# A change to a kernel

A Trainium2 kernel in Tile for eight cores. Each change is traced through the code before it is run; then its result is given, and at the end why.

## The inputs

From the reference program:

~~~python
D_MODEL = 1024
BATCH = 1
SEQ = 512
DEPTH = 2
H_ATTN = 8
D_ATTN = 64
ATTN_QK = H_ATTN * 2 * D_ATTN
ATTN_V = H_ATTN * 2 * D_ATTN
Q_BLOCK = 128
N_BUCKETS = 32
MAX_DISTANCE = 128
H_MLSTM = 4
DK_MLSTM = 128
DV_MLSTM = 256
MLSTM_QK = H_MLSTM * DK_MLSTM
MLSTM_V = H_MLSTM * DV_MLSTM
N_MLSTM_GATES = 4
CONV_WIDTH = 3
MLSTM_CHUNK = 64
D_FF = ((8 * D_MODEL // 3 + 255) // 256) * 256
EPS = 1e-6
SPLIT_SIZES = (ATTN_QK, ATTN_QK, ATTN_V, MLSTM_QK, MLSTM_QK, MLSTM_V, MLSTM_V,
               N_MLSTM_GATES * H_MLSTM, D_MODEL, D_MODEL)
D_IN = 2 * ATTN_QK + ATTN_V + 2 * MLSTM_QK + 2 * MLSTM_V + N_MLSTM_GATES * H_MLSTM + 2 * D_MODEL
kernel_name = 'hybrid_diffattn_mlstm_encoder'
_drawn_inputs = setup_float32
def setup_float32(seed: int = 0) -> dict:
    key = jax.random.key(0)
    ks = jax.random.split(key, 24)
    nrm = jax.random.normal
    D = D_MODEL
    def gain(k, n):
        return 1.0 + 0.05 * nrm(k, (DEPTH, n), jnp.float32)
    ib = 0.1 * nrm(ks[13], (DEPTH, 2, H_MLSTM), jnp.float32)
    fb = jnp.linspace(3.0, 6.0, H_MLSTM, dtype=jnp.float32) + 0.1 * nrm(ks[14], (DEPTH, 2, H_MLSTM), jnp.float32)
    return {
        'x': nrm(ks[0], (BATCH, SEQ, D), jnp.float32),
        'rel_bias': 0.5 * nrm(ks[1], (N_BUCKETS, H_ATTN), jnp.float32),
        'ln_mix_pre': gain(ks[2], D),
        'ln_mix_post': gain(ks[3], D),
        'ln_ffn_pre': gain(ks[4], D),
        'ln_ffn_post': gain(ks[5], D),
        'w_in': nrm(ks[6], (DEPTH, D, D_IN), jnp.float32) * D ** -0.5,
        'lambda_q1': 0.1 * nrm(ks[7], (DEPTH, D_ATTN), jnp.float32),
        'lambda_k1': 0.1 * nrm(ks[8], (DEPTH, D_ATTN), jnp.float32),
        'lambda_q2': 0.1 * nrm(ks[9], (DEPTH, D_ATTN), jnp.float32),
        'lambda_k2': 0.1 * nrm(ks[10], (DEPTH, D_ATTN), jnp.float32),
        'attn_subln': gain(ks[11], 2 * D_ATTN),
        'mlstm_conv': nrm(ks[12], (DEPTH, CONV_WIDTH, 2 * MLSTM_QK), jnp.float32) * CONV_WIDTH ** -0.5,
        'mlstm_gate_bias': jnp.concatenate([ib, fb], axis=1),
        'mlstm_norm': gain(ks[15], MLSTM_V),
        'w_branch_attn': nrm(ks[16], (DEPTH, ATTN_V, D), jnp.float32) * ATTN_V ** -0.5,
        'w_branch_mlstm': nrm(ks[17], (DEPTH, MLSTM_V, D), jnp.float32) * MLSTM_V ** -0.5,
        'w_out': nrm(ks[18], (DEPTH, D, D), jnp.float32) * D ** -0.5,
        'w_gate_up': nrm(ks[19], (DEPTH, D, 2 * D_FF), jnp.float32) * D ** -0.5,
        'w_down': nrm(ks[20], (DEPTH, D_FF, D), jnp.float32) * D_FF ** -0.5,
    }
def setup_float32(seed=0):
    import zlib
    import numpy as np
    out = dict(_drawn_inputs(seed))
    spreads = {}
    factors = {'lambda_q2': 3.392}
    for name, (base, spread) in spreads.items():
        noise = np.random.default_rng([zlib.crc32(name.encode()), seed]).standard_normal(out[name].shape)
        drawn = base * np.exp(spread * noise) if base else spread * noise
        out[name] = __import__('jax').numpy.asarray(drawn.astype(out[name].dtype))
    for name, factor in factors.items():
        out[name] = (out[name] * factor).astype(out[name].dtype)
    return out
def setup_inputs():
    return {k: jnp.asarray(v).astype(jnp.bfloat16) for k, v in setup_float32(0).items()}
~~~

## The kernel

This version passes the check below. Parts that the changes do not touch are left out, as marked.

~~~python
import math
from contextlib import nullcontext
import numpy as np
import ml_dtypes
import concourse.bass as bass
from concourse import mybir
BF = mybir.dt.bfloat16
F32 = mybir.dt.float32
I32 = mybir.dt.int32
ALU = mybir.AluOpType
ACT = mybir.ActivationFunctionType
CORES = ("core_a", "core_b", "hbm")
GROUPS = [list(range(8))]
DEPTH = 2
NH = 2
HT = 256
TOK = 32
EPS = 1e-6
def input_shard_spec():
    return {
        "rel_bias": (None, CORES),
        "w_branch_attn": (None, None, CORES),
        "w_branch_mlstm": (None, None, CORES),
        "w_out": (None, CORES, None),
        "w_down": (None, CORES, None),
        "mlstm_norm": (None, CORES),
        "mlstm_gate_bias": (None, None, ("core_a", "core_b")),
    }
def _bucket_onehot():
    rel = np.arange(1024) - 511
    n = np.abs(rel)
    thr = np.array([1, 2, 3, 4, 5, 6, 7, 8, 12, 16, 23, 32, 46, 64, 91])
    b = np.searchsorted(thr, n, side="right") + np.where(rel > 0, 16, 0)
    oh = np.zeros((32, 1024), np.float32)
    oh[b, np.arange(1024)] = 8.0
    return oh
def kernel(tc, ins, outs):
# ... lines 38 to 48 left out
    bf_tab[:, 2] = np.where(i >= j, 0.0, 1.0e4)
    bf_tab[:, 3] = np.where(i <= j, 0.0, 1.0e4)
    c_bf = nc.inline_tensor(bf_tab.astype(ml_dtypes.bfloat16), name="c_bf")
    c_oh = nc.inline_tensor(_bucket_onehot().astype(ml_dtypes.bfloat16), name="c_oh")
    f_tab = np.zeros((128, 6, 128), np.float32)
    f_tab[:, 0] = np.eye(128)
    f_tab[:, 1] = (j <= i).astype(np.float32)
    f_tab[:, 2] = (j >= i).astype(np.float32)
    f_tab[:, 3] = 1.0
    f_tab[0, 4] = 1.0
    f_tab[32, 5] = 1.0
    c_f = nc.inline_tensor(f_tab, name="c_f")
    brow_d = nc.dram_tensor("brow_scratch", [1, 1024], BF)
    ET = mybir.EngineType
# ... lines 63 to 71 left out
    ):
        xr = ap_.tile([64, 1024], BF, name="xr")
        for hf in range(NH):
            nc.sync.dma_start(out=xr[hf * 32 : hf * 32 + 32, :], in_=ins["x"][0, bass.ds(pid_s * TOK + hf * HT, TOK), :])
        LN = ("ln_mix_pre", "ln_mix_post", "ln_ffn_pre", "ln_ffn_post")
        vec0_r = cp.tile([16, 128], BF, name="vec0_r")
        vecs_r = cp.tile([64, 128], BF, name="vecs_r")
        cbf = cp.tile([128, 4, 128], BF, name="cbf")
        nc.scalar.dma_start(out=cbf[:], in_=c_bf[:, :, :])
        nc.scalar.dma_start(out=vec0_r[:], in_=ins[LN[0]][:, :].rearrange("l (k p) -> (l k) p", p=128))
        IDB = cbf[:, 0, :]
        JB = cbf[:, 1, :]
        maskt = cbf[:, 2:4, :]
        def win(l, c0, idx=None):
            idx = pid_s if idx is None else idx
            return ins["w_in"][l, :, bass.ds(idx * 128 + c0, 128)].rearrange("(k p) c -> p k c", p=128)
        def alloc_in(l):
            w = {}
            for nm in ("aq", "ak", "mq", "mk"):
                w[nm] = wp.tile([128, 8, 128], BF, name=f"w_{nm}{l}", tag=f"w_{nm}")
            w["tok"] = wp.tile([128, 8, 388], BF, name=f"w_tok{l}", tag="w_tok")
            w["g16"] = wp.tile([128, 8, 16], BF, name=f"w_g16{l}", tag="w_g16")
            return w
        def load_tok(l, w):
            q = nc.sync
            q.dma_start(out=w["g16"][:], in_=ins["w_in"][l, :, 6144:6160].rearrange("(k p) c -> p k c", p=128))
            q.dma_start(out=w["tok"][:, :, 0:128], in_=win(l, 2048))
            q.dma_start(out=w["tok"][:, :, 128:256], in_=win(l, 4096))
            q.dma_start(out=w["tok"][:, :, 256:384], in_=win(l, 5120))
        def fix_gates(w):
            nc.vector.tensor_copy(
                w["tok"][:, :, 384:388].unsqueeze(3),
                w["g16"][:].rearrange("p k (g h) -> p k g h", h=4)[:, :, :, bass.ds(hd_v, 1)],
            )
        def load_qk(l, w, names):
            src = {"aq": win(l, 0), "ak": win(l, 1024), "mq": win(l, 3072, hd), "mk": win(l, 3584, hd)}
            for nm in names:
                nc.sync.dma_start(out=w[nm][:], in_=src[nm])
        def alloc_mix(l, w):
            for nm in ("ga", "gm", "bra", "brm"):
                w[nm] = wp.tile([128, 8, 128], BF, name=f"w_{nm}{l}", tag=f"w_{nm}")
            w["out"] = wp.tile([128, 1024], BF, name=f"w_out{l}", tag="w_out")
        def load_mix(l, w, names):
            src = {
                "ga": win(l, 6160), "gm": win(l, 7184),
                "bra": ins["w_branch_attn"][l].rearrange("(k p) c -> p k c", p=128),
                "brm": ins["w_branch_mlstm"][l].rearrange("(k p) c -> p k c", p=128),
                "out": ins["w_out"][l],
            }
            for nm in names:
                nc.sync.dma_start(out=w[nm][:], in_=src[nm])
        def alloc_ffn(l, w):
            w["gu"] = wp.tile([128, 8, 704], BF, name=f"w_gu{l}", tag="w_gu")
            w["dn"] = wp.tile([128, 3, 1024], BF, name=f"w_dn{l}", tag="w_dn")
        def load_ffn(l, w):
            q = nc.sync
            q.dma_start(out=w["gu"][:, :, 0:352], in_=ins["w_gate_up"][l, :, bass.ds(pid_s * 352, 352)].rearrange("(k p) c -> p k c", p=128))
            q.dma_start(out=w["gu"][:, :, 352:704], in_=ins["w_gate_up"][l, :, bass.ds(pid_s * 352 + 2816, 352)].rearrange("(k p) c -> p k c", p=128))
            q.dma_start(out=w["dn"][:, 0:2, :], in_=ins["w_down"][l, 0:256, :].rearrange("(k p) c -> p k c", p=128))
            q.dma_start(out=w["dn"][0:96, 2, :], in_=ins["w_down"][l, 256:352, :])
        def holds(w, names, src):
            for nm in names:
                if nm == "out":
                    spots = [w[nm][0:1, 0:1]]
                else:
                    at = {"tok": (0, 128, 256), "gu": (0, 352)}.get(nm, (0,))
                    spots = [w[nm][0:1, 0, c : c + 1] for c in at]
                    if nm == "dn":
                        spots.append(w[nm][0:1, 2, 0:1])
                for spot in spots:
                    nc.gpsimd.tensor_copy(spot, src)
        W = [alloc_in(0), alloc_in(1) if False else None]
        load_tok(0, W[0])
        for n_, nm in enumerate(LN[1:]):
# ... lines 146 to 151 left out
        gbr = cp.tile([1, DEPTH * 4], BF, name="gbr")
        nc.scalar.dma_start(out=gbr[:], in_=ins["mlstm_gate_bias"][:, :, :].rearrange("l g o -> o (l g)"))
        rb = cp.tile([32, 1], BF, name="rb")
        nc.scalar.dma_start(out=rb[:], in_=ins["rel_bias"][:, :])
        onehot = cp.tile([32, 1024], BF, name="onehot")
        nc.scalar.dma_start(out=onehot[:], in_=c_oh[:, :])
        cf = cp.tile([128, 6, 128], F32, name="cf")
        nc.scalar.dma_start(out=cf[:], in_=c_f[:, :, :])
        ident = cf[:, 0, :]
        ones_f = cf[:, 3, :]
        lamr = cp.tile([1, 4, DEPTH * 64], BF, name="lamr")
        for n_, nm in enumerate(("lambda_q1", "lambda_k1", "lambda_q2", "lambda_k2")):
            nc.scalar.dma_start(out=lamr[:, n_, :], in_=ins[nm][:, :].rearrange("(o l) d -> o (l d)", o=1))
        ones_b = cp.tile([128, 128], BF, name="ones_b")
        nc.vector.memset(ones_b[:], 1.0)
        mean_b = cp.tile([128, 128], BF, name="mean_b")
        nc.vector.memset(mean_b[:], 1.0 / 1024)
        onesc = cp.tile([128, 1], F32, name="onesc")
        nc.vector.memset(onesc[:], 1.0)
        onesr = cp.tile([1, 128], F32, name="onesr")
        nc.vector.memset(onesr[:], 1.0)
        epsr = cp.tile([1, TOK], F32, name="epsr")
        nc.vector.memset(epsr[:], EPS)
        xT = [ap_.tile([128, 8, TOK], F32, name=f"xT{hf}") for hf in range(NH)]
        vec0 = cp.tile([128, 16], F32, name="vec0")
        vecs = cp.tile([128, 64], F32, name="vecs")
        def gvec(nm, l):
            n_ = LN.index(nm)
            return vec0[:, l * 8 : l * 8 + 8] if n_ == 0 else vecs[:, (2 * n_ - 2 + l) * 8 : (2 * n_ - 2 + l) * 8 + 8]
        def rsqrt_of(dst, m, n, tag):
            P = dst.shape[0]
            y = wk.tile([P, n], F32, name=f"rs_y{tag}")
            t = wk.tile([P, n], F32, name=f"rs_t{tag}")
            nc.vector.tensor_scalar(y[:].bitcast(I32), m.bitcast(I32), -0.5, float(0x5F3759DF), op0=ALU.mult, op1=ALU.add)
            for it in range(2):
                o = dst if it == 1 else y[:]
                nc.vector.tensor_tensor(t[:], y[:], y[:], op=ALU.mult)
                nc.vector.scalar_tensor_tensor(t[:], t[:], -0.5, m, op0=ALU.mult, op1=ALU.mult)
                nc.vector.scalar_tensor_tensor(o, t[:], 1.5, y[:], op0=ALU.add, op1=ALU.mult)
        def rsqrt(dst, src, scale, n, tag):
            m = wk.tile([dst.shape[0], n], F32, name=f"rs_m{tag}")
            nc.vector.tensor_scalar(m[:], src, scale, EPS, op0=ALU.mult, op1=ALU.add)
            rsqrt_of(dst, m[:], n, tag)
        def bc_t(ap2):
            return ap2.unsqueeze(2).to_broadcast([128, 8, TOK])
        def bc_k(ap2):
            return ap2.unsqueeze(1).to_broadcast([128, 8, TOK])
        def normed(src3, g, dst):
            sq = wk.tile([128, 8, TOK], BF, name="nsq")
            nc.vector.tensor_tensor(sq[:], src3, src3, op=ALU.mult)
            ps = pav.tile([128, TOK], F32, name="av")
            nc.tensor.matmul(ps[:], onesr[:], epsr[:], start=True, stop=False)
            for k in range(8):
                nc.tensor.matmul(ps[:], mean_b[:], sq[:, k, :], start=False, stop=(k == 7))
            t = wk.tile([128, 8, TOK], F32, name="pn")
            nc.vector.tensor_tensor(t[:], src3, bc_t(g), op=ALU.mult)
            r = wk.tile([128, TOK], F32, name="nr")
            rsqrt_of(r[:], ps[:], TOK, "n")
            nc.vector.tensor_tensor(dst, t[:], bc_k(r[:]), op=ALU.mult)
        def post_norm(yT, hf, g):
            t = wk.tile([128, 8, TOK], F32, name="pn2")
            normed(yT[:], g, t[:])
            nc.vector.tensor_tensor(xT[hf][:], xT[hf][:], t[:], op=ALU.add)
        def pre_norm(hf, g):
            ho = wk.tile([128, TOK, 8], BF, name="hown")
            normed(xT[hf][:], g, ho[:].rearrange("p t k -> p k t"))
            return ho
        def gather_start(*pairs):
            with tc.collective(replica_groups=GROUPS, shared_outs=[d for d, _ in pairs], sems=len(pairs)) as cc:
                waits = []
                for (d, x), recv in zip(pairs, cc.sems):
                    inc = cc.remote_dma_broadcast_einops(d, x, remote_sem=recv, repeat="R p f -> S p R f")
                    waits.append((cc, recv, inc, d))
            def wait():
                for cc, recv, inc, d in waits:
                    cc.wait_inc(recv, inc, acquire=[d])
            return wait
        def gather_h(hf, ho, name):
            t = ap_.tile([128, 8, TOK, 8], BF, name=name, tag=f"hG{hf}")
            return t, gather_start((t[:].rearrange("p r t k -> p r (t k)"), ho[:].rearrange("p t k -> p (t k)")))
        def rs_start(dst, src, hf):
            with tc.collective(
                replica_groups=GROUPS, shared_outs=[dst], shared_ins=[src], sems=1, stream=f"rs{hf}"
            ) as cc:
                (recv,) = cc.sems
                inc = cc.remote_dma_broadcast_einops(
                    dst, src.rearrange("p m (s t) -> p m s t", s=8), remote_sem=recv,
                    reduce="R p m S t -> S p m t", op=ALU.add,
                )
            return lambda: cc.wait_inc(recv, inc, acquire=[dst], acquire_for_writing=[src])
        def flat(t):
            return t[:].rearrange("p r t k -> p (r t) k")
# ... lines 244 to 246 left out
        with tc.manual_schedule(**ordered):
            v0ps = psc.tile([128, 16], BF, name="s")
            xtp = psc.tile([128, 8, 64], BF, name="s")
# ... lines 250 to 262 left out
            wait1()
            rest = ("aq", "ak", "brm", "bra", "ga", "gm", "out", "gu", "dn")
            holds(W[0], rest, cur[1][0:1, 0, 0, 0:1])
            load_qk(0, W[0], ("aq", "ak"))
            fix_gates(W[0])
            vps = psc.tile([128, 64], BF, name="s")
            nc.tensor.transpose(vps[:], vecs_r[:], IDB[0:64, 0:64])
            nc.vector.tensor_copy(vecs[:], vps[:])
        zi = cp.tile([128, 4, 33], F32, name="zi")
        nc.vector.memset(zi[:], 0.0)
        ex = cp.tile([128, 2, 4], F32, name="ex")
        nc.vector.memset(ex[:], 0.0)
        M = cp.tile([33, 512], F32, name="M")
        nc.vector.memset(M[:], 0.0)
        vM = cp.tile([128, 4, 129], BF, name="vM")
        nc.vector.memset(vM[:, :, 128:129], 1.0)
        raws = []
        for nm in ("mqp", "mkp"):
            t = cp.tile([128, 514], BF, name=nm)
# ... lines 282 to 284 left out
        def inproj(l):
            w = W[l]
            a = dict(
                qT=ap_.tile([128, 512], BF, name="qT"), kT=ap_.tile([128, 512], BF, name="kT"),
                vA=ap_.tile([128, 4, 128], BF, name="vA"), sgo=ap_.tile([128, 4, 128], BF, name="sgo"),
                G=ap_.tile([128, 4, 4], F32, name="G"),
                tga=ap_.tile([128, 512], BF, name="tga"), tgm=ap_.tile([128, 512], BF, name="tgm"),
            )
            def copy(hf, dst, src):
                if hf == 0:
                    nc.scalar.activation(dst, src, ACT.Copy)
                else:
                    nc.vector.tensor_copy(dst, src)
            def projT(nm, hf):
                ps = pp.tile([128, HT], F32, name="pp")
                for k in range(8):
                    nc.tensor.matmul(ps[:], w[nm][:, k, :], flat(cur[hf])[:, :, k], start=(k == 0), stop=(k == 7))
                return ps
            def tok(b):
                hf, b2 = divmod(b, 2)
                ps = pp.tile([128, 388], F32, name="pp")
                for k in range(8):
                    lhs = flat(cur[hf])[:, b2 * 128 : b2 * 128 + 128, k]
                    nc.tensor.matmul(ps[:], lhs, w["tok"][:, k, :], start=(k == 0), stop=(k == 7))
# ... lines 309 to 316 left out
                nc.scalar.activation(a["vA"][:, b, :], ps[:, 0:128], ACT.Copy)
            def raw(n_, hf):
                copy(hf, raws[n_][:, 1 + hf * HT : 1 + (hf + 1) * HT], projT(("mq", "mk")[n_], hf)[:])
            def aq(hf):
                copy(hf, a["qT"][:, hf * HT : (hf + 1) * HT], projT("aq", hf)[:])
            def ak(hf):
                nc.scalar.activation(a["kT"][:, hf * HT : (hf + 1) * HT], projT("ak", hf)[:], ACT.Copy)
            def gates():
                G = a["G"]
                fab = wk.tile([128, 4, 2], F32, name="fab")
                lf = wk.tile([128, 2, 4], F32, name="lf")
                nc.vector.tensor_scalar(fab[:], G[:, :, 2:4], -1.0, None, op0=ALU.mult)
                nc.vector.tensor_tensor(fab[:], fab[:], G[:, :, 2:4], op=ALU.max)
                warm = wk.tile([128, 1], F32, name="warm")
                nc.scalar.activation(warm[:], onesc[:], ACT.Ln)
                nc.scalar.activation(fab[:], fab[:], ACT.Exp, scale=-1.0)
                nc.scalar.activation(fab[:], fab[:], ACT.Ln, bias=1.0)
                nc.scalar.activation(warm[:], onesc[:], ACT.Tanh)
                nc.vector.scalar_tensor_tensor(
                    lf[:].rearrange("p d b -> p b d"), G[:, :, 2:4], 0.0, fab[:], op0=ALU.min, op1=ALU.subtract
                )
                zero = zi[:, 0, 1:2].to_broadcast([128, 3])
                nc.vector.tensor_tensor_scan(ex[:, 0, 1:4], zero, lf[:, 0, 0:3], 0.0, op0=ALU.add, op1=ALU.add)
                nc.vector.tensor_tensor_scan(ex[:, 1, 2::-1], zero, lf[:, 1, 3:0:-1], 0.0, op0=ALU.add, op1=ALU.add)
                a["lf"] = lf
            def gates2():
                F = pav.tile([128, 2, 4], F32, name="av")
                for d in range(2):
                    nc.tensor.matmul(F[:, d, :], cf[:, 1 + d, :], a["lf"][:, d, :], start=True, stop=False)
                    nc.tensor.matmul(F[:, d, :], ones_f, ex[:, d, :], start=False, stop=True)
                a_c = ap_.tile([128, 2, 4], F32, name="a_c")
                Fs = ap_.tile([128, 2, 4], F32, name="Fs")
                nc.vector.tensor_copy(Fs[:], F[:])
                nc.vector.tensor_tensor(a_c[:], a["G"][:, :, 0:2].rearrange("p b d -> p d b"), Fs[:], op=ALU.subtract)
                nc.vector.tensor_copy(zi[:, :, 0:33:32], a_c[:].rearrange("p d b -> p b d"))
                ar = pp.tile([33, 512], F32, name="pp")
                for b in range(4):
                    nc.tensor.transpose(ar[:, b * 128 : (b + 1) * 128], zi[:, b, :], ident)
                a.update(a_c=a_c, Fs=Fs, ar=ar)
            a.update(gates2=gates2, projT=projT, tok=tok, raw=raw, aq=aq, ak=ak, gates=gates)
            return a
        with tc.manual_schedule(**ordered):
            convd = cp.tile([128, DEPTH, 6, 128], BF, name="convd")
# ... lines 360 to 363 left out
            mnorm = cp.tile([128, DEPTH], F32, name="mnorm")
            nc.vector.tensor_scalar(mnorm[:], vecs[:, 60:62], 0.5, None, op0=ALU.mult)
            subln = cp.tile([128, DEPTH], F32, name="subln")
            for l in range(DEPTH):
                li = 0.8 - 0.6 * math.exp(-0.3 * l)
                nc.vector.tensor_scalar(subln[:, l : l + 1], vecs[:, 62 + l : 63 + l], 1.0 - li, None, op0=ALU.mult)
            A = inproj(0)
            A["tok"](0)
            A["tok"](1)
            brow = cp.tile([1, 1024], BF, name="brow")
            for n_ in range(2):
                bps = psc.tile([1, 512], F32, name="s")
                nc.tensor.matmul(bps[:], rb[:], onehot[:, n_ * 512 : (n_ + 1) * 512], start=True, stop=True)
                nc.scalar.activation(brow[:, n_ * 512 : (n_ + 1) * 512], bps[:], ACT.Copy)
            nc.sync.dma_start(out=brow_d[:, :], in_=brow[:])
            tflip = cp.tile([128, 896], BF, name="tflip")
            nc.sync.dma_start(out=tflip[:], in_=bass.AP(tensor=brow_d, offset=0, ap=[[1, 128], [1, 896]]))
            load_mix(0, W[0], ("brm", "bra", "ga", "gm", "out"))
            load_ffn(0, W[0])
            A["raw"](0, 0)
            A["raw"](1, 0)
            A["aq"](0)
            A["ak"](0)
            lamp = cp.tile([1, 2, DEPTH, 64], F32, name="lamp")
# ... lines 388 to 391 left out
            lams = cp.tile([1, 2 * DEPTH], F32, name="lams")
            nc.vector.tensor_reduce(lams[:], lamp[:].rearrange("o n l d -> o (n l) d"), axis=mybir.AxisListType.X, op=ALU.add)
            lame = cp.tile([1, 2 * DEPTH], F32, name="lame")
            nc.scalar.activation(lame[:], lams[:], ACT.Exp)
            lamd = cp.tile([1, DEPTH], F32, name="lamd")
            nc.vector.tensor_tensor(lamd[:], lame[:, DEPTH : 2 * DEPTH], lame[:, 0:DEPTH], op=ALU.subtract)
            lps = pav.tile([128, DEPTH], F32, name="av")
            nc.tensor.matmul(lps[:], ones_f[0:1, :], lamd[:], start=True, stop=True)
            nlam = cp.tile([128, DEPTH], F32, name="nlam")
# ... lines 401 to 406 left out
            tbias = cp.tile([128, 896], BF, name="tbias")
            for n_ in range(2):
                bps2 = psc.tile([128, 448], F32, name="s")
                nc.tensor.matmul(bps2[:], JB, tflip[:, n_ * 448 : (n_ + 1) * 448], start=True, stop=True)
                nc.vector.tensor_copy(tbias[:, n_ * 448 : (n_ + 1) * 448], bps2[:])
            A["raw"](0, 1)
            A["raw"](1, 1)
            A["gates2"]()
            A["aq"](1)
            A["ak"](1)
        for l in range(DEPTH):
            w = W[l]
# ... lines 419 to 422 left out
            P, NMX, SM, O, OSS = {}, {}, {}, {}, {}
            def att_mm(qb, pool, name):
                NMX[qb] = []
                for c in range(2):
                    s = pool.tile([128, 512], F32, name=name)
                    nc.tensor.matmul(
                        s[:], qT[c * 64 : c * 64 + 64, qb * 128 : (qb + 1) * 128], kT[c * 64 : c * 64 + 64, :],
                        start=True, stop=True,
                    )
                    NMX[qb].append(s)
            def att_max(qb):
                P[qb] = ap_.tile([128, 2, 512], BF, name=f"p{qb}")
                SM[qb] = wk.tile([128, 2], F32, name="smx")
                nmx = wk.tile([128, 2], F32, name="nmx")
                for c in range(2):
                    sb_ = wk.tile([128, 512], F32, name="sb")
                    nc.vector.tensor_tensor_reduce(
                        out=sb_[:], in0=NMX[qb][c][:], in1=tbias[:, 384 - 128 * qb : 896 - 128 * qb], scale=-0.125,
                        scalar=1e30, op0=ALU.add, op1=ALU.min, accum_out=nmx[:, c : c + 1],
                    )
                    nc.scalar.activation(
                        P[qb][:, c, :], sb_[:], ACT.Exp, scale=-1.0, bias=nmx[:, c : c + 1],
                        accum_out=SM[qb][:, c : c + 1],
                    )
            def att_s(qb):
                att_mm(qb, psc, "s")
                att_max(qb)
            def att_t(qb):
                p, sm = P[qb], SM[qb]
                rr = wk.tile([128, 2], F32, name="rr")
                cc_ = wk.tile([128, 1], F32, name="ccf")
                dg = wk.tile([128, 128], BF, name="dgl")
                nc.vector.reciprocal(rr[:], sm[:])
                nc.vector.scalar_tensor_tensor(
                    cc_[:], rr[:, 1:2], nlam[:, l : l + 1], sm[:, 0:1], op0=ALU.mult, op1=ALU.mult
                )
                nc.vector.tensor_scalar(dg[:], IDB, cc_[:], None, op0=ALU.mult)
                tp = psc.tile([128, 4, 128], F32, name="s")
                for kb in range(4):
                    ks = slice(kb * 128, (kb + 1) * 128)
                    nc.tensor.matmul(tp[:, kb, :], p[:, 0, ks], IDB, start=True, stop=False)
                    nc.tensor.matmul(tp[:, kb, :], p[:, 1, ks], dg[:], start=False, stop=True)
                paT = wk.tile([128, 4, 128], BF, name="paT")
                nc.scalar.activation(paT[:], tp[:], ACT.Copy)
                O[qb] = (paT, rr)
            def att_v(qb):
                paT, rr = O[qb]
                o = pav.tile([128, 128], F32, name="av")
                for kb in range(4):
                    nc.tensor.matmul(o[:], paT[:, kb, :], vA[:, kb, :], start=(kb == 0), stop=(kb == 3))
                oj = wk.tile([128, 128], BF, name="oj")
                if qb % 2 == 0:
                    OSS[qb // 2] = wk.tile([128, 2], F32, name="oss")
                nc.scalar.activation(
                    oj[:], o[:], ACT.Square, scale=rr[:, 0:1], accum_out=OSS[qb // 2][:, qb % 2 : qb % 2 + 1]
                )
                O[qb] = (o, rr)
            aG = [ap_.tile([128, 8, HT], BF, name=f"aG{hf}") for hf in range(NH)]
            def att_piece(hf):
                ors = wk.tile([128, 2], F32, name="ors")
                rsqrt(ors[:], OSS[hf][:], 1.0 / 128, 2, "o")
                tp2 = pp.tile([128, 2, 128], BF, name="pp")
                for b2 in range(2):
                    o, rr = O[hf * 2 + b2]
                    an = wk.tile([128, 128], BF, name="an")
                    nc.vector.tensor_scalar(an[:], o[:], rr[:, 0:1], ors[:, b2 : b2 + 1], op0=ALU.mult, op1=ALU.mult)
                    nc.tensor.transpose(tp2[:, b2, :], an[:], IDB)
                aT = wk.tile([128, HT], BF, name="aT")
                nc.scalar.activation(
                    aT[:], tp2[:].rearrange("p a b -> p (a b)"), ACT.Copy, scale=subln[:, l : l + 1]
                )
                return aG[hf][:], aT[:]
            order = tc.manual_schedule(**ordered)
            order.__enter__()
            qm = ap_.tile([128, 512], BF, name="qm")
            km = ap_.tile([128, 512], BF, name="km")
            cs, ths = [], []
            for n_ in range(2):
                c = psc.tile([128, 512], F32, name="s")
                for t in range(3):
                    nc.tensor.matmul(
                        c[:], convd[:, l, n_ * 3 + t, :], raws[n_][:, t : t + 512], start=(t == 0), stop=(t == 2)
                    )
                th = wk.tile([128, 512], BF, name="convt")
                nc.scalar.activation(th[:], c[:], ACT.Tanh, scale=0.5)
                cs.append(c)
                ths.append(th)
# ... lines 510 to 518 left out
            for d in range(2):
                ps = pp.tile([128, 512], F32, name="pp")
                nc.tensor.matmul(ps[:], cf[32 * d : 32 * d + 1, 3, :], M[32 * d : 32 * d + 1, :], start=True, stop=True)
                mb.append(ps)
                ps = pav.tile([128, 4, 128], F32, name="av")
# ... lines 524 to 531 left out
            S = {}
            def scores(jb):
                S[jb] = psc.tile([128, 512], F32, name="s")
                nc.tensor.matmul(S[jb][:], km[:, jb * 128 : (jb + 1) * 128], qm[:], start=True, stop=True)
            ws = [[None] * 4 for _ in range(2)]
            fl = ap_.tile([128, 2, 4], F32, name="fl")
            def weights(jb):
                for d in range(2):
                    wt = wk.tile([128, 512], F32, name="wt")
# ... lines 541 to 546 left out
                    wst = ap_.tile([128, 512], BF, name=f"ws{d}{jb}")
# ... lines 548 to 556 left out
            cps = pp.tile([128, 4, 33], F32, name="pp")
# ... lines 558 to 566 left out
            hm = ap_.tile([128, 4, 128], BF, name="hm")
            hss = ap_.tile([128, 4], F32, name="hss")
            for ib in range(4):
                if ib == 2:
                    att_mm(1, psc, "s")
                av = pav.tile([128, 2, 129], F32, name="av")
                isl = slice(ib * 128, ib * 128 + 128)
                for d in range(2):
                    js = list(range(0, ib + 1)) if d == 0 else list(range(ib, 4))
# ... lines 576 to 579 left out
                den = wk.tile([128, 2], F32, name="den")
                dcol = av[:, :, 128:129].rearrange("p a b -> p (a b)")
                nc.vector.scalar_tensor_tensor(den[:], dcol, -1.0, fl[:, :, ib], op0=ALU.mult, op1=ALU.max)
                nc.vector.tensor_tensor(den[:], den[:], dcol, op=ALU.max)
                nc.vector.reciprocal(den[:], den[:])
                ht = wk.tile([128, 128], F32, name="htmp")
                hu = wk.tile([128, 128], F32, name="htmp2")
                nc.scalar.activation(ht[:], av[:, 0, 0:128], ACT.Copy, scale=den[:, 0:1])
                nc.vector.scalar_tensor_tensor(
                    hu[:], av[:, 1, 0:128], den[:, 1:2], ht[:], op0=ALU.mult, op1=ALU.add
                )
                hj = wk.tile([128, 128], BF, name="oj")
                nc.scalar.activation(hj[:], hu[:], ACT.Square, accum_out=hss[:, ib : ib + 1])
                nc.vector.scalar_tensor_tensor(hm[:, ib, :], sgo[:, ib, :], 1.0, hu[:], op0=ALU.add, op1=ALU.mult)
            ssG = ap_.tile([128, 8, 4], F32, name="ssG")
            wait_ss = gather_start((ssG[:], hss[:]))
            def gates_out(hf):
                sl = slice(hf * HT, (hf + 1) * HT)
                nc.scalar.activation(tga[:, sl], projT("ga", hf)[:], ACT.Tanh, scale=0.5)
                nc.scalar.activation(tgm[:, sl], projT("gm", hf)[:], ACT.Tanh, scale=0.5)
# ... lines 600 to 606 left out
            pair = wk.tile([128, 4], F32, name="pair")
            ssp = wk.tile([128, 2, 4], F32, name="ssp")
            nc.vector.tensor_copy(ssp[:], ssG[:, bass.ds(hd_v * 2, 2), :])
            nc.vector.tensor_tensor(pair[:], ssp[:, 0, :], ssp[:, 1, :], op=ALU.add)
            hrs = wk.tile([128, 4], F32, name="hrs")
            rsqrt(hrs[:], pair[:], 1.0 / 256, 4, "h")
            mG = ap_.tile([128, 8, 512], BF, name="mG")
            hn = wk.tile([128, 4, 128], BF, name="hn")
            for b in range(4):
                nc.vector.tensor_scalar(hn[:, b, :], hm[:, b, :], hrs[:, b : b + 1], None, op0=ALU.mult)
            att_v(1)
            att_mm(3, psc, "s")
            tp2 = pp.tile([128, 4, 128], BF, name="pp")
            for b in range(4):
                nc.tensor.transpose(tp2[:, b, :], hn[:, b, :], IDB)
            mT = wk.tile([128, 512], BF, name="mT")
            nc.scalar.activation(mT[:], tp2[:].rearrange("p a b -> p (a b)"), ACT.Copy, scale=mnorm[:, l : l + 1])
            wait = gather_start(att_piece(0), (mG[:], mT[:]))
            att_max(3)
            if l == 0:
                gates_out(0)
            att_t(2)
            att_t(3)
            att_v(2)
            att_v(3)
            gates_out(1)
            piece = att_piece(1)
            wait()
            wait = gather_start(piece)
            def evac_part(dst, ps, m2, act_only=False):
                if act_only or m2 % 2 == 0:
                    nc.scalar.activation(dst, ps, ACT.Copy, scale=0.5)
                else:
                    nc.vector.tensor_scalar(dst, ps, 0.5, None, op0=ALU.mult)
            def mix_out(hf):
                sl = slice(hf * HT, (hf + 1) * HT)
                pm_ = pp.tile([128, HT], F32, name="pp")
                for k in range(8):
                    nc.tensor.matmul(pm_[:], w["brm"][:, k, :], mG[:, k, sl], start=(k == 0), stop=(k == 7))
                pa_ = pp.tile([128, HT], F32, name="pp")
                for k in range(8):
                    nc.tensor.matmul(pa_[:], w["bra"][:, k, :], aG[hf][:, k, :], start=(k == 0), stop=(k == 7))
                t1 = wk.tile([128, HT], F32, name="mg1")
                t2 = wk.tile([128, HT], F32, name="mg2")
                mg = wk.tile([128, HT], BF, name="mg")
                nc.vector.scalar_tensor_tensor(t2[:], tgm[:, sl], 1.0, pm_[:], op0=ALU.add, op1=ALU.mult)
                nc.vector.scalar_tensor_tensor(t1[:], tga[:, sl], 1.0, pa_[:], op0=ALU.add, op1=ALU.mult)
                nc.vector.tensor_tensor(mg[:], t1[:], t2[:], op=ALU.add)
                part = ap_.tile([128, 8, HT], BF, name=f"part{hf}")
                for m2 in range(4):
                    ps = pp.tile([128, 2, HT], F32, name="pp")
                    for m in range(2):
                        mm = m2 * 2 + m
                        nc.tensor.matmul(ps[:, m, :], w["out"][:, mm * 128 : (mm + 1) * 128], mg[:], start=True, stop=True)
                    evac_part(part[:, m2 * 2 : m2 * 2 + 2, :], ps[:], m2)
                yT = ap_.tile([128, 8, TOK], BF, name=f"yT{hf}")
                return yT, rs_start(yT[:], part[:], hf)
            ACTS, PART = {}, {}
            def ffn_up(hf, hG, ms):
                if 0 in ms:
                    ACTS[hf] = wk.tile([128, 3, HT], BF, name="ffact")
                act = ACTS[hf]
                for m in ms:
                    n_ = 128 if m < 2 else 96
                    pg = pp.tile([128, HT], F32, name="pp")
                    pu = pp.tile([128, HT], F32, name="pp")
# ... lines 673 to 678 left out
                    th = wk.tile([128, HT], BF, name="ffth")
                    t1 = wk.tile([128, HT], F32, name="fft1")
# ... lines 681 to 685 left out
            def ffn_down(hf, ms):
                act = ACTS[hf]
                if 0 in ms:
                    PART[hf] = ap_.tile([128, 8, HT], BF, name=f"part{hf}")
                part = PART[hf]
                for m2 in ms:
                    ps = pp.tile([128, 2, HT], F32, name="pp")
# ... lines 693 to 701 left out
                if 3 in ms:
                    yT = ap_.tile([128, 8, TOK], BF, name=f"yT{hf}")
                    return yT, rs_start(yT[:], part[:], hf)
            hG2 = [None, None]
            y0, w0 = mix_out(0)
            wait()
            w0()
            y1, w1 = mix_out(1)
            post_norm(y0, 0, gvec("ln_mix_post", l))
            ho = pre_norm(0, gvec("ln_ffn_pre", l))
            hG2[0], g0 = gather_h(0, ho, f"hG2_{l}0")
# ... lines 713 to 732 left out
            def last(hf, oGt):
                xb = wk.tile([128, 8, TOK], BF, name="xb")
                nc.vector.tensor_copy(xb[:], xT[hf][:])
                ops_ = psc.tile([TOK, 8, 128], BF, name="s")
                for k in range(8):
                    nc.tensor.transpose(ops_[:, k, :], xb[:, k, :], IDB)
                oo = wk.tile([TOK, 1024], BF, name="oo")
                nc.scalar.activation(oo[:], ops_[:].rearrange("p a b -> p (a b)"), ACT.Copy)
                return oGt[hf * 32 : hf * 32 + 32], oo[:]
            def store(hf, oGt):
                nc.sync.dma_start(
                    out=out[0, hf * HT : (hf + 1) * HT, :].rearrange("(r p) f -> p r f", p=TOK),
                    in_=oGt[hf * 32 : hf * 32 + 32],
                )
# ... lines 747 to 752 left out
            if nxt:
# ... lines 754 to 760 left out
                A = inproj(l + 1)
# ... lines 762 to 780 left out
                A["raw"](0, 1)
                A["raw"](1, 1)
                A["gates2"]()
                A["aq"](1)
                A["ak"](1)
            else:
                oGt = ap_.tile([64, 8, 1024], BF, name="oG")
# ... lines 788 to 797 left out
~~~

## The check

Each version is built for the chip and then run in the instruction-level simulator with its race detector on. The run must end, and the outputs must be finite and agree with the reference within bounds. A version can fail by a data race, a semaphore race, a deadlock, NaN or inf, wrong values, a read of memory that it has not written, or a refusal by the build. The simulator fills memory that was never written with NaN and refuses most reads of bytes that still belong to an earlier tile. Tile gives a tile its slot at its first write; tiles of one tag take their slots in the order in which the code first writes them, while other ready work may be reordered; a deadlock over slots is found when the kernel is built.

## Change 1, to the kernel above

~~~diff
--- before.py
+++ after.py
@@ -50,13 +50,11 @@
     bf_tab[:, 3] = np.where(i <= j, 0.0, 1.0e4)
     c_bf = nc.inline_tensor(bf_tab.astype(ml_dtypes.bfloat16), name="c_bf")
     c_oh = nc.inline_tensor(_bucket_onehot().astype(ml_dtypes.bfloat16), name="c_oh")
-    f_tab = np.zeros((128, 6, 128), np.float32)
+    f_tab = np.zeros((128, 4, 128), np.float32)
     f_tab[:, 0] = np.eye(128)
     f_tab[:, 1] = (j <= i).astype(np.float32)
     f_tab[:, 2] = (j >= i).astype(np.float32)
     f_tab[:, 3] = 1.0
-    f_tab[0, 4] = 1.0
-    f_tab[32, 5] = 1.0
     c_f = nc.inline_tensor(f_tab, name="c_f")
     brow_d = nc.dram_tensor("brow_scratch", [1, 1024], BF)
     ET = mybir.EngineType
@@ -155,8 +153,7 @@
         nc.scalar.dma_start(out=rb[:], in_=ins["rel_bias"][:, :])
         onehot = cp.tile([32, 1024], BF, name="onehot")
         nc.scalar.dma_start(out=onehot[:], in_=c_oh[:, :])
-        cf = cp.tile([128, 6, 128], F32, name="cf")
-        nc.scalar.dma_start(out=cf[:], in_=c_f[:, :, :])
+        cf = cp.tile([128, 4, 128], F32, name="cf")
         ident = cf[:, 0, :]
         ones_f = cf[:, 3, :]
         lamr = cp.tile([1, 4, DEPTH * 64], BF, name="lamr")
@@ -216,8 +213,8 @@
             ho = wk.tile([128, TOK, 8], BF, name="hown")
             normed(xT[hf][:], g, ho[:].rearrange("p t k -> p k t"))
             return ho
-        def gather_start(*pairs):
-            with tc.collective(replica_groups=GROUPS, shared_outs=[d for d, _ in pairs], sems=len(pairs)) as cc:
+        def gather_start(*pairs, stream=None):
+            with tc.collective(replica_groups=GROUPS, shared_outs=[d for d, _ in pairs], sems=len(pairs), stream=stream) as cc:
                 waits = []
                 for (d, x), recv in zip(pairs, cc.sems):
                     inc = cc.remote_dma_broadcast_einops(d, x, remote_sem=recv, repeat="R p f -> S p R f")
@@ -264,6 +261,7 @@
             rest = ("aq", "ak", "brm", "bra", "ga", "gm", "out", "gu", "dn")
             holds(W[0], rest, cur[1][0:1, 0, 0, 0:1])
             load_qk(0, W[0], ("aq", "ak"))
+            nc.sync.dma_start(out=cf[:], in_=c_f[:, :, :])
             fix_gates(W[0])
             vps = psc.tile([128, 64], BF, name="s")
             nc.tensor.transpose(vps[:], vecs_r[:], IDB[0:64, 0:64])
@@ -318,7 +316,7 @@
             def raw(n_, hf):
                 copy(hf, raws[n_][:, 1 + hf * HT : 1 + (hf + 1) * HT], projT(("mq", "mk")[n_], hf)[:])
             def aq(hf):
-                copy(hf, a["qT"][:, hf * HT : (hf + 1) * HT], projT("aq", hf)[:])
+                nc.scalar.activation(a["qT"][:, hf * HT : (hf + 1) * HT], projT("aq", hf)[:], ACT.Copy)
             def ak(hf):
                 nc.scalar.activation(a["kT"][:, hf * HT : (hf + 1) * HT], projT("ak", hf)[:], ACT.Copy)
             def gates():
@@ -328,7 +326,6 @@
                 nc.vector.tensor_scalar(fab[:], G[:, :, 2:4], -1.0, None, op0=ALU.mult)
                 nc.vector.tensor_tensor(fab[:], fab[:], G[:, :, 2:4], op=ALU.max)
                 warm = wk.tile([128, 1], F32, name="warm")
-                nc.scalar.activation(warm[:], onesc[:], ACT.Ln)
                 nc.scalar.activation(fab[:], fab[:], ACT.Exp, scale=-1.0)
                 nc.scalar.activation(fab[:], fab[:], ACT.Ln, bias=1.0)
                 nc.scalar.activation(warm[:], onesc[:], ACT.Tanh)
@@ -339,11 +336,27 @@
                 nc.vector.tensor_tensor_scan(ex[:, 0, 1:4], zero, lf[:, 0, 0:3], 0.0, op0=ALU.add, op1=ALU.add)
                 nc.vector.tensor_tensor_scan(ex[:, 1, 2::-1], zero, lf[:, 1, 3:0:-1], 0.0, op0=ALU.add, op1=ALU.add)
                 a["lf"] = lf
+            a["qm"] = ap_.tile([128, 512], BF, name="qm")
+            a["km"] = ap_.tile([128, 512], BF, name="km")
+            a["cs"], a["ths"] = [], []
+            def conv(n_):
+                c = psc.tile([128, 512], F32, name="s")
+                for t in range(3):
+                    nc.tensor.matmul(
+                        c[:], convd[:, l, n_ * 3 + t, :], raws[n_][:, t : t + 512], start=(t == 0), stop=(t == 2)
+                    )
+                th = wk.tile([128, 512], BF, name="convt")
+                nc.scalar.activation(th[:], c[:], ACT.Tanh, scale=0.5)
+                a["cs"].append(c)
+                a["ths"].append(th)
             def gates2():
                 F = pav.tile([128, 2, 4], F32, name="av")
                 for d in range(2):
                     nc.tensor.matmul(F[:, d, :], cf[:, 1 + d, :], a["lf"][:, d, :], start=True, stop=False)
                     nc.tensor.matmul(F[:, d, :], ones_f, ex[:, d, :], start=False, stop=True)
+                a["F"] = F
+            def gates3():
+                F = a["F"]
                 a_c = ap_.tile([128, 2, 4], F32, name="a_c")
                 Fs = ap_.tile([128, 2, 4], F32, name="Fs")
                 nc.vector.tensor_copy(Fs[:], F[:])
@@ -353,7 +366,7 @@
                 for b in range(4):
                     nc.tensor.transpose(ar[:, b * 128 : (b + 1) * 128], zi[:, b, :], ident)
                 a.update(a_c=a_c, Fs=Fs, ar=ar)
-            a.update(gates2=gates2, projT=projT, tok=tok, raw=raw, aq=aq, ak=ak, gates=gates)
+            a.update(gates2=gates2, gates3=gates3, conv=conv, projT=projT, tok=tok, raw=raw, aq=aq, ak=ak, gates=gates)
             return a
         with tc.manual_schedule(**ordered):
             convd = cp.tile([128, DEPTH, 6, 128], BF, name="convd")
@@ -367,17 +380,17 @@
             for l in range(DEPTH):
                 li = 0.8 - 0.6 * math.exp(-0.3 * l)
                 nc.vector.tensor_scalar(subln[:, l : l + 1], vecs[:, 62 + l : 63 + l], 1.0 - li, None, op0=ALU.mult)
-            A = inproj(0)
-            A["tok"](0)
-            A["tok"](1)
             brow = cp.tile([1, 1024], BF, name="brow")
             for n_ in range(2):
                 bps = psc.tile([1, 512], F32, name="s")
                 nc.tensor.matmul(bps[:], rb[:], onehot[:, n_ * 512 : (n_ + 1) * 512], start=True, stop=True)
                 nc.scalar.activation(brow[:, n_ * 512 : (n_ + 1) * 512], bps[:], ACT.Copy)
-            nc.sync.dma_start(out=brow_d[:, :], in_=brow[:])
+            nc.scalar.dma_start(out=brow_d[:, :], in_=brow[:])
             tflip = cp.tile([128, 896], BF, name="tflip")
-            nc.sync.dma_start(out=tflip[:], in_=bass.AP(tensor=brow_d, offset=0, ap=[[1, 128], [1, 896]]))
+            nc.scalar.dma_start(out=tflip[:], in_=bass.AP(tensor=brow_d, offset=0, ap=[[1, 128], [1, 896]]))
+            A = inproj(0)
+            A["tok"](0)
+            A["tok"](1)
             load_mix(0, W[0], ("brm", "bra", "ga", "gm", "out"))
             load_ffn(0, W[0])
             A["raw"](0, 0)
@@ -412,6 +425,9 @@
             A["raw"](0, 1)
             A["raw"](1, 1)
             A["gates2"]()
+            A["conv"](0)
+            A["gates3"]()
+            A["conv"](1)
             A["aq"](1)
             A["ak"](1)
         for l in range(DEPTH):
@@ -449,7 +465,7 @@
                 att_max(qb)
             def att_t(qb):
                 p, sm = P[qb], SM[qb]
-                rr = wk.tile([128, 2], F32, name="rr")
+                rr = ap_.tile([128, 2], F32, name=f"rr{qb}")
                 cc_ = wk.tile([128, 1], F32, name="ccf")
                 dg = wk.tile([128, 128], BF, name="dgl")
                 nc.vector.reciprocal(rr[:], sm[:])
@@ -494,19 +510,7 @@
                 return aG[hf][:], aT[:]
             order = tc.manual_schedule(**ordered)
             order.__enter__()
-            qm = ap_.tile([128, 512], BF, name="qm")
-            km = ap_.tile([128, 512], BF, name="km")
-            cs, ths = [], []
-            for n_ in range(2):
-                c = psc.tile([128, 512], F32, name="s")
-                for t in range(3):
-                    nc.tensor.matmul(
-                        c[:], convd[:, l, n_ * 3 + t, :], raws[n_][:, t : t + 512], start=(t == 0), stop=(t == 2)
-                    )
-                th = wk.tile([128, 512], BF, name="convt")
-                nc.scalar.activation(th[:], c[:], ACT.Tanh, scale=0.5)
-                cs.append(c)
-                ths.append(th)
+            qm, km, cs, ths = A["qm"], A["km"], A["cs"], A["ths"]
             nc.vector.tensor_tensor_scan(
                 M[0:1, :], zi[0:1, 0, 1:2].to_broadcast([1, 512]), ar[0:1, :], 0.0, op0=ALU.max, op1=ALU.max
             )
@@ -566,9 +570,8 @@
             att_max(0)
             hm = ap_.tile([128, 4, 128], BF, name="hm")
             hss = ap_.tile([128, 4], F32, name="hss")
-            for ib in range(4):
-                if ib == 2:
-                    att_mm(1, psc, "s")
+            AV = {}
+            def av_mm(ib):
                 av = pav.tile([128, 2, 129], F32, name="av")
                 isl = slice(ib * 128, ib * 128 + 128)
                 for d in range(2):
@@ -583,14 +586,26 @@
                 nc.vector.tensor_tensor(den[:], den[:], dcol, op=ALU.max)
                 nc.vector.reciprocal(den[:], den[:])
                 ht = wk.tile([128, 128], F32, name="htmp")
+                nc.scalar.activation(ht[:], av[:, 0, 0:128], ACT.Copy, scale=den[:, 0:1])
+                AV[ib] = (av, den, ht)
+            def av_out(ib):
+                av, den, ht = AV[ib]
                 hu = wk.tile([128, 128], F32, name="htmp2")
-                nc.scalar.activation(ht[:], av[:, 0, 0:128], ACT.Copy, scale=den[:, 0:1])
                 nc.vector.scalar_tensor_tensor(
                     hu[:], av[:, 1, 0:128], den[:, 1:2], ht[:], op0=ALU.mult, op1=ALU.add
                 )
                 hj = wk.tile([128, 128], BF, name="oj")
                 nc.scalar.activation(hj[:], hu[:], ACT.Square, accum_out=hss[:, ib : ib + 1])
                 nc.vector.scalar_tensor_tensor(hm[:, ib, :], sgo[:, ib, :], 1.0, hu[:], op0=ALU.add, op1=ALU.mult)
+            av_mm(0)
+            av_mm(1)
+            av_out(0)
+            av_mm(2)
+            att_mm(1, psc, "s")
+            av_out(1)
+            av_mm(3)
+            av_out(2)
+            av_out(3)
             ssG = ap_.tile([128, 8, 4], F32, name="ssG")
             wait_ss = gather_start((ssG[:], hss[:]))
             def gates_out(hf):
@@ -615,30 +630,31 @@
             for b in range(4):
                 nc.vector.tensor_scalar(hn[:, b, :], hm[:, b, :], hrs[:, b : b + 1], None, op0=ALU.mult)
             att_v(1)
-            att_mm(3, psc, "s")
             tp2 = pp.tile([128, 4, 128], BF, name="pp")
             for b in range(4):
                 nc.tensor.transpose(tp2[:, b, :], hn[:, b, :], IDB)
             mT = wk.tile([128, 512], BF, name="mT")
             nc.scalar.activation(mT[:], tp2[:].rearrange("p a b -> p (a b)"), ACT.Copy, scale=mnorm[:, l : l + 1])
-            wait = gather_start(att_piece(0), (mG[:], mT[:]))
+            wait_m = gather_start((mG[:], mT[:]), stream="m")
+            att_mm(3, psc, "s")
+            att_t(2)
+            piece = att_piece(0)
+            wait_a = gather_start(piece)
             att_max(3)
             if l == 0:
                 gates_out(0)
-            att_t(2)
+            att_v(2)
             att_t(3)
-            att_v(2)
+            gates_out(1)
             att_v(3)
-            gates_out(1)
-            piece = att_piece(1)
-            wait()
-            wait = gather_start(piece)
+            wait_m()
+            wait_a()
             def evac_part(dst, ps, m2, act_only=False):
                 if act_only or m2 % 2 == 0:
                     nc.scalar.activation(dst, ps, ACT.Copy, scale=0.5)
                 else:
                     nc.vector.tensor_scalar(dst, ps, 0.5, None, op0=ALU.mult)
-            def mix_out(hf):
+            def mix_in(hf):
                 sl = slice(hf * HT, (hf + 1) * HT)
                 pm_ = pp.tile([128, HT], F32, name="pp")
                 for k in range(8):
@@ -646,6 +662,9 @@
                 pa_ = pp.tile([128, HT], F32, name="pp")
                 for k in range(8):
                     nc.tensor.matmul(pa_[:], w["bra"][:, k, :], aG[hf][:, k, :], start=(k == 0), stop=(k == 7))
+                return pa_, pm_
+            def mix_out(hf, pa_, pm_):
+                sl = slice(hf * HT, (hf + 1) * HT)
                 t1 = wk.tile([128, HT], F32, name="mg1")
                 t2 = wk.tile([128, HT], F32, name="mg2")
                 mg = wk.tile([128, HT], BF, name="mg")
@@ -703,10 +722,13 @@
                     yT = ap_.tile([128, 8, TOK], BF, name=f"yT{hf}")
                     return yT, rs_start(yT[:], part[:], hf)
             hG2 = [None, None]
-            y0, w0 = mix_out(0)
+            pa_, pm_ = mix_in(0)
+            piece = att_piece(1)
+            wait = gather_start(piece)
+            y0, w0 = mix_out(0, pa_, pm_)
             wait()
             w0()
-            y1, w1 = mix_out(1)
+            y1, w1 = mix_out(1, *mix_in(1))
             post_norm(y0, 0, gvec("ln_mix_post", l))
             ho = pre_norm(0, gvec("ln_ffn_pre", l))
             hG2[0], g0 = gather_h(0, ho, f"hG2_{l}0")
@@ -781,6 +803,9 @@
                 A["raw"](0, 1)
                 A["raw"](1, 1)
                 A["gates2"]()
+                A["conv"](0)
+                A["gates3"]()
+                A["conv"](1)
                 A["aq"](1)
                 A["ak"](1)
             else:
~~~

### Trace

1. Hunks in order.
 - `f_tab` and `cf` go from 6 planes to 4.
 - The `cf` load moves from the scalar queue to the sync queue, after `load_qk(0, W[0], ("aq", "ak"))`.
 - `gather_start` gains `stream`.
 - `aq` always copies on ScalarE; one `warm` Ln goes.
 - `conv` moves into `inproj` with `qm`, `km`, `cs`, `ths` (tags `s`, `convt`).
 - `gates2` splits into `gates2` and `gates3` (tags `av`, `pp`, buffers `zi`, `ar`).
 - The brow block moves before `inproj(0)`, its DMAs to the scalar queue.
 - `rr` moves to `ap_` with a name per `qb`.
 - The `ib` loop becomes `av_mm` and `av_out`.
 - The mG gather leaves the aG[0] gather and takes stream "m"; `att_mm(3)`, `att_t(2)`, `att_piece(0)`, `att_v(2)`, `gates_out(1)` and `att_piece(1)` are reordered.
 - `mix_out` splits into `mix_in` and `mix_out`.
 - Layer 1 gets the same conv and gates3 calls.

2. `cf` planes. Printed readers are `cf[:, 0, :]`, `cf[:, 1 + d, :]` with d = 0, 1, `cf[:, 3, :]`, and `cf[32 * d : 32 * d + 1, 3, :]`. The highest index is 3 of 4. Plane 3 is all ones, so rows 0 and 32 are ones. Both sides of the DMA are [128, 4, 128]. Lines 524-531 and 558-566 are left out, so a use of plane 4 or 5 there cannot be ruled out by reading; the printed broadcast already uses plane 3.

3. Is `cf` read before its new write? The start block's printed transpose uses `IDB`, which is `cbf`. `normed` uses `onesr`, `epsr` and `mean_b`. The first printed reads are `ones_f[0:1, :]` for `lps` and plane `1 + d` in `gates2`, both written after the start block. The DMA precedes them in the trace, so Tile gives them a wait on its completion. Lines 250-262 are unseen, but the tiles printed around them, `v0ps` and `xtp`, are bf16, while `ident` is fp32.

4. brow. `rb` and `onehot` are loaded on the scalar queue before. `bps` takes `s` twice, each freed by its Copy into `brow`. Does the `tflip` read overtake the `brow_d` write? The Trainium skill's DMA page says one queue does not order two dependent DMAs, so only a semaphore helps. The two instructions name the same `brow_d` tensor in the same trace order as before, and Tile's dependency tracking emits the wait; only the issuing engine differs. The largest element read is 127 + 895 = 1022 of 1024. ScalarE may stall at that wait, but the brow DMA needs nothing later from ScalarE.

5. conv in layer 0. `raws[n_]` columns: `raw(n_, 0)` writes 1..256, `raw(n_, 1)` writes 257..512, and `t : t + 512` reaches 513, an edge column. All four raw calls precede `conv(0)`. The edges belong to lines 282-284, left out and unaltered. `l` inside `conv` is `inproj`'s parameter, so layer 1 uses `convd[:, 1]`. In layer 1 the raw calls again come before conv, and layer 0's convs were traced earlier, so Tile orders the overwrite.

6. Slots for conv. `c` takes two `s` slots, held until the unseen lines 510-518 form `qm` and `km`. From `conv(0)` the printed allocations are `ar` (`pp`), `c` (`s`), `aq` and `ak` (`pp`). No `s` user comes between, apart from what lines 419-422 might hold. `convt` has two live tiles before and after. `F` stays in `av` over `conv(0)` only, and `gates3` reads it through `a["F"]`. `ar` is published by `a.update` in `gates3`, before the layer loop begins. `qm` and `km` get slots at first write, so creating layer 1's tiles early claims nothing.

7. `av` rotation, taking the least that the old code needs: `att_v(0)` and `att_v(1)` both hold `o` until `att_piece(0)`, so at least two slots. Trip: `av_mm(0)` takes slot 0, `av_mm(1)` slot 1, `av_out(0)` finishes slot 0, `av_mm(2)` takes slot 0, `av_out(1)` frees slot 1, `av_mm(3)` takes it, then `av_out(2)` and `av_out(3)`. `den` and `htmp` follow the same pattern of two live tiles. `hss` columns 0..3 are all written before `gather_start((ssG[:], hss[:]))`. `att_mm(1)` still falls after the third group of matmuls has its `av` slot, and `att_max(1)` still follows.

8. `rr`. In the new order `att_t(2)` comes before `att_piece(0)`, which reads `O[0]` and `O[1]`. Would `rr` of block 0 be recycled under a rotating `wk` tag? The names `rr0`..`rr3` remove that. `O[qb] = (o, rr)` is set by `att_v(1)` before `att_piece(0)`. `smx` has less overlap than before, since `att_t(2)` now ends SM[2] before `att_max(3)`. `paT` of block 2 is consumed by `att_v(2)` before `att_t(3)`.

9. `s` slots around `att_mm(3)`. It takes two, held until `att_max(3)`. `att_t(2)` now sits between and writes `tp`, a [128, 4, 128] fp32 tile of 2048 bytes, one bank. With two `s` slots, `tp` would wait for a release that comes only from `att_max(3)`, placed later in an ordered schedule. Three slots suffice, because `paT` frees `tp`. The pool lines 63-71 are left out, so the count is not visible.

10. `pp` slots around `mix_in(0)`. `pm_` and `pa_` hold two, and `att_piece(1)` then needs a third for `tp2` before `mix_out` reads the pair. With two slots this too would wait. PSUM has 8 banks; 3 + 3 + 2 for `psc`, `pp` and `pav` fits both new demands exactly. That division is consistent with all printed code, but is not proved. After `aT` frees `tp2`, the order is `pm_`, `pa_` read, then `ps`, as before.

11. Collectives. `wait_m` acquires mG and `wait_a` acquires aG[0]; both run before `mix_in(0)` reads `mG[:, k, sl]` and `aG[0]`. aG[1] is started after that and `wait()` runs before `mix_in(1)`. Each call has its own `cc`, `recv` and `inc`, and each closure keeps its own `waits` list. In flight together are mG on "m" and aG[0] on the default stream; `stream` is a keyword that `rs_start` already passes. The aG[0] sources `aT` and `mT` are different tiles. All cores trace the same order, so no core waits on one that starts the gathers in another order. Whether an explicit None equals the omitted argument is unprinted, though it is the natural default.

12. Operands. `aq` as a ScalarE Copy from PSUM to bf16 SBUF is legal. `warm` is still written by Tanh. `gates_out(1)` fills the second half of `tga` and `tgm` before `mix_out(1)`. The `mix_out(1, *mix_in(1))` order of `pa_, pm_` matches the return.

13. Weighing. No race or unwritten read follows from the printed lines. The main open failure is a slot deadlock; next come unseen uses of `cf` planes 4 and 5. The riskiest new access is `att_piece(0)` reading `rr` after `att_t(2)`, closed by `rr = ap_.tile([128, 2], F32, name=f"rr{qb}")`. The forecast is a pass, with deadlock as the main alternative.

Verdict before the run: it passes the check (chance of passing: 77 in 100).

### Result

The version passed the check.

## Why change 1 passed

A near version deadlocked:

~~~text
concourse.bass_interp.DeadlockException: Deadlock detected!
Tile rr_809 (needed by I-812, InstReciprocal from kernel.py::471) is waiting for a slot of tag 'rr' (without tag= or offset=, a tile's tag is its name) of pool 'wk' (bufs=2); all of that tag's slots are held by rr_713, rr_747.
If the tiles on a line above must be live at the same time, raise bufs= for their tag or give some of them another tag.
Core 0, ins I-813, InstTensorScalarPtr from kernel.py::472 deadlocked waiting for instruction I-812, InstReciprocal from kernel.py::471 to complete in instruction I-813
[cut]
~~~

From that version to this one:

~~~diff
--- before.py
+++ after.py
@@ -466,5 +466,5 @@
             def att_t(qb):
                 p, sm = P[qb], SM[qb]
-                rr = wk.tile([128, 2], F32, name="rr")
+                rr = ap_.tile([128, 2], F32, name=f"rr{qb}")
                 cc_ = wk.tile([128, 1], F32, name="ccf")
                 dg = wk.tile([128, 128], BF, name="dgl")
~~~

The weakest place is `att_t(2)`, which now comes before `piece = att_piece(0)`. In the kernel before the change, `att_piece(0)` came first, inside `gather_start(att_piece(0), (mG[:], mT[:]))`. That released the `rr` tiles of blocks 0 and 1 before block 2 wrote its own, and so protected the old line `rr = wk.tile([128, 2], F32, name="rr")`.

In the new order `O[0]` and `O[1]` still hold their `rr`, because `att_piece(0)` reads `rr[:, 0:1]` in the VectorE `tensor_scalar` that makes `an`. Block 2 is the third live tile of a tag with two slots. The near version's message says this: `rr_809` waits for tag `rr` of pool `wk` (bufs=2), held by `rr_713` and `rr_747`, likely blocks 0 and 1. Its waiting instruction I-812 is `nc.vector.reciprocal(rr[:], sm[:])`. The reads that would free a slot are later VectorE work in the order, so the wait cannot end.

The passing version differs only in `rr = ap_.tile([128, 2], F32, name=f"rr{qb}")`. Without `tag=` or `offset=` a tile's tag is its name, so each block has a tag of its own. The rule comes from the message: tiles live together need enough slots or separate tags.

On a chip. No chip run of this version is shown, and a pass in the simulator leaves that open.

The trace in hindsight. Step 8 decided it: it paired the moved `att_t(2)` with `rr0`..`rr3`, and step 13 named that access as the riskiest. Step 8 asked about recycling; the near run shows that the shared tag ends in a slot deadlock.

Step 7 is false in "`att_mm(1)` still falls after the third group of matmuls has its `av` slot". Formerly `if ib == 2:` issued `att_mm(1)` before that group's `av` tile; now `av_mm(2)` comes first. Step 11 is wrong to call both `aT` and `mT` sources of aG[0]: `mT` is the source of mG, in `gather_start((mG[:], mT[:]), stream="m")`.

The pass settles the doubts about `psc` and `pp` slots, planes 4 and 5 of `cf`, and `stream=None`. The 3 + 3 + 2 bank split in step 10 was a guess and is not shown. The two-slot waits in steps 9 and 10 were not run. Steps 2, 3, 6 and 7 leaned on left-out lines.

To carry over. When a reorder moves a producer ahead of the last reader of earlier tiles with the same tag, count the tiles live at its first write against that tag's bufs, including tiles kept alive through Python containers such as `O[qb]`.
